# A change to a kernel

A Trainium2 kernel in Tile. Each change is traced through the code before it is run; then its result is given, and at the end why.

## The inputs

From the reference program:

~~~python
D_MODEL = 1024
BATCH = 1
SEQ = 1024
DEPTH = 1
CHUNK = 64
N_META = 16
HEAD_DIM = 64
H_FOX = 8
H_RWKV = 8
W_FOX = H_FOX * HEAD_DIM
W_RWKV = H_RWKV * HEAD_DIM
LORA_W = 64
LORA_A = 64
LORA_G = 128
N_RWKV_IN = 3 * W_RWKV + LORA_W + LORA_A + LORA_G
N_GATES = 2 * D_MODEL
N_IN = 3 * W_FOX + H_FOX + N_RWKV_IN + N_GATES
D_FF = 2816
CONV_W = 3
Q_BLOCK = 128
NORM_EPS = 1e-6
GN_EPS = HEAD_DIM * 1e-5
IN_SPLITS = (W_FOX, 2 * W_FOX, 3 * W_FOX, 3 * W_FOX + H_FOX, 3 * W_FOX + H_FOX + N_RWKV_IN)
RWKV_SPLITS = (W_RWKV, 2 * W_RWKV, 3 * W_RWKV, 3 * W_RWKV + LORA_W, 3 * W_RWKV + LORA_W + LORA_A)
kernel_name = 'hybrid_fox_rwkv7_streaming_block'
_first_inputs = setup_inputs
~~~

The reference program's inputs, by name, type and shape:

~~~text
x: float32 [1, 1024, 1024]
meta_tokens: float32 [16, 1024]
norm_mix: float32 [1, 1024]
norm_ffn: float32 [1, 1024]
w_in: float32 [1, 1024, 5384]
fox_q_norm: float32 [1, 64]
fox_k_norm: float32 [1, 64]
fox_f_bias: float32 [1, 8]
rwkv_shift_mu: float32 [1, 1792]
rwkv_w0: float32 [1, 512]
rwkv_w_up: float32 [1, 64, 512]
rwkv_a0: float32 [1, 512]
rwkv_a_up: float32 [1, 64, 512]
rwkv_g_up: float32 [1, 128, 512]
rwkv_k_k: float32 [1, 512]
rwkv_k_a: float32 [1, 512]
rwkv_r_k: float32 [1, 8, 64]
rwkv_gn_w: float32 [1, 512]
rwkv_gn_b: float32 [1, 512]
w_branch_fox: float32 [1, 512, 1024]
w_branch_rwkv: float32 [1, 512, 1024]
gate_bias: float32 [1, 2048]
w_out: float32 [1, 1024, 1024]
ffn_up: float32 [1, 1024, 5632]
ffn_conv: float32 [1, 3, 5632]
ffn_down: float32 [1, 2816, 1024]
~~~

## The kernel

This version passes the check below. Parts that the changes do not touch are left out, as marked.

~~~python
import math
from contextlib import ExitStack, nullcontext
import concourse.bass as bass
import concourse.tile as tile
from concourse import mybir
F32 = mybir.dt.float32
F32R = mybir.dt.float32r
BF16 = mybir.dt.bfloat16
I32 = mybir.dt.int32
AF = mybir.ActivationFunctionType
ALU = mybir.AluOpType
AX = mybir.AxisListType
PSUM = bass.MemoryType.PSUM
DRAM = bass.MemoryType.DRAM
P = 128
D = 1024
KD = 8
SEQ = 1024
N_META = 16
L = 1040
NCH = 17
LP = NCH * 64
D_FF = 2816
NORM_EPS = 1e-6
GN_EPS = 64 * 1e-5
KAPPA = math.exp(-0.5)
NP_ = 4
T0 = 14
LT = L - T0
CW = [(14, 356), (356, 698), (698, 1040)]
CF = [(16, 356), (356, 698), (698, 1040)]
GS = [4, 4, 4, 4, 3, 3]
CHA = [(0, 348), (348, 696), (696, 1040)]
CV = [(0, 384), (384, 768), (768, 1040)]
G = [(0, 384), (384, 768), (768, 1040)]
NU = 9
_PCOLS = {}
# ... lines 38 to 43 left out
NPAR = _n
class K:
    pass
def constants(S):
    nc, A, cp = S.nc, S.A, S.cp
    par = cp.tile([P, NPAR], F32, name="par")
    nc.sync.dma_start(out=par[:], in_=A["par"])
    S.par = lambda name, i=0: par[:, _PCOLS[name][0] + i:_PCOLS[name][0] + i + 1]
    S.pr = lambda name: par[:, _PCOLS[name][0]:_PCOLS[name][0] + _PCOLS[name][1]]
    S.ident = cp.tile([P, P], F32, name="ident")
    nc.sync.dma_start(out=S.ident[:], in_=A["ident"])
    S.ones = cp.tile([P, P], F32, name="ones")
    nc.vector.memset(S.ones[:], 1.0 / D)
    S.eps = cp.tile([P, 1], F32, name="eps")
    nc.vector.memset(S.eps[:], NORM_EPS)
    S.geps = cp.tile([P, 1], F32, name="geps")
    nc.vector.memset(S.geps[:], GN_EPS)
    S.wc = cp.tile([P, NCH, 4], F32, name="wc")
def constants2(S):
    nc, A, cp = S.nc, S.A, S.cp
    def lin(src, n, a, b):
        t = cp.tile([P, n], F32, name="lin_" + src)
        nc.gpsimd.tensor_scalar(out=t[:], in0=S.pr(src), scalar1=a, scalar2=b, op0=ALU.mult, op1=ALU.add)
        return t
    S.mu1 = lin("mu", 14, -1.0, 1.0)
    S.w0h = lin("w0", 4, 0.5, 0.0)
    S.a0h = lin("a0", 4, 0.5, 0.0)
    S.kah = lin("k_a", 4, 0.5, 0.0)
    S.kab = cp.tile([P, 4], F32, name="kab")
    nc.gpsimd.tensor_scalar(out=S.kab[:], in0=S.pr("k_a"), scalar1=-0.5, scalar2=1.0, op0=ALU.mult, op1=ALU.add)
    S.qg8 = lin("qg", 1, 0.125, 0.0)
    S.bo = cp.tile([P, P], F32, name="bo")
    nc.sync.dma_start(out=S.bo[:], in_=A["bo"])
    S.bo64 = cp.tile([P, P], F32, name="bo64")
    nc.gpsimd.tensor_scalar(out=S.bo64[:], in0=S.bo[:], scalar1=1.0 / 64, scalar2=0.0, op0=ALU.mult, op1=ALU.add)
    S.cmask = cp.tile([P, P], F32, name="cmask")
    nc.sync.dma_start(out=S.cmask[:], in_=A["cmask"])
    amf = S.wp.tile([P, P], F32, name="amf", tag="wf", bufs=3)
    nc.sync.dma_start(out=amf[:], in_=A["amask"])
    S.identb = cp.tile([P, P], BF16, name="identb")
    nc.gpsimd.tensor_copy(out=S.identb[:], in_=S.ident[:])
    S.amask = cp.tile([P, P], BF16, name="amaskb")
    nc.gpsimd.tensor_copy(out=S.amask[:], in_=amf[:])
def stage0(S):
    nc, tc = S.nc, S.tc
    S.xhi = {}
    S.xh = [S.xp.tile([P, L + 2], F32R, name="xh", tag="x") for _ in range(KD)]
    S.xl = [S.xp.tile([P, L + 2], F32R, name="xl", tag="x") for _ in range(KD)]
    for k in range(KD):
        nc.gpsimd.memset(S.xh[k][:, 0:2].bitcast(F32), 0.0)
        nc.gpsimd.memset(S.xl[k][:, 0:2].bitcast(F32), 0.0)
    with tc.tile_pool(name="s0", bufs=1) as p0:
        T = lambda name, bufs, tag=None: p0.tile([P, 384], F32, name=name, tag=tag or name, bufs=bufs)
        xs, w0 = [], []
        for c, (t0, t1) in enumerate(G):
            tl = [p0.tile([P, 2, 384], F32, name="xt", bufs=8) for _ in range(4)]
            for k in range(4):
                nc.sync.dma_start(out=tl[k][:, :, :t1 - t0], in_=S.A["xT"][:, 2 * k:2 * k + 2, t0:t1])
            xs.append([tl[k // 2][:, k % 2] for k in range(KD)])
            if c == 0:
                constants(S)
            if c < 2:
                w0.append(wload(S, S.A["w_rw"][c], KD, p0))
                u = p0.tile([P, 512], F32, name=("lup", "gup")[c])
                nc.sync.dma_start(out=u[:], in_=S.A[("lup", "gup")[c]])
                if c:
                    gup = u
                else:
                    lup = u
            if c == 1:
                constants2(S)
        def stats(c):
            n = G[c][1] - G[c][0]
            xt = xs[c]
            sq = []
            na = 2
            for k in range(KD):
                with tc.issue_after(S.xhi[k].ins) if c == 1 else nullcontext():
                    sq.append(T("sq", 4))
                    nc.scalar.activation(out=sq[k][:, :n], in_=xt[k][:, :n], func=AF.Square)
                    if k >= na:
                        nc.vector.tensor_tensor(out=sq[k % na][:, :n], in0=sq[k % na][:, :n], in1=sq[k][:, :n], op=ALU.add)
            ps = psum(S, "st")
            rsqrt_rows(S, p0, ps, sq[:na], n, S.ones[:, 0:1], 1, eps=NORM_EPS)
            return ps
        def norm(c, ps):
            t0, t1 = G[c]
            n = t1 - t0
            for k in range(KD):
                xt = xs[c][k]
                nc.vector.scalar_tensor_tensor(out=xt[:, :n], in0=xt[:, :n], scalar=S.par("norm_mix", k),
                                               in1=ps[:, :n], op0=ALU.mult, op1=ALU.mult)
                S.xhi[k] = nc.scalar.copy(out=S.xh[k][:, 2 + t0:2 + t1], in_=xt[:, :n])
                eng = nc.vector if k % 2 else nc.gpsimd
                eng.tensor_tensor(out=S.xl[k][:, 2 + t0:2 + t1], in0=xt[:, :n], in1=S.xh[k][:, 2 + t0:2 + t1], op=ALU.subtract)
        def lora(c):
            t0, t1 = G[c]
            n = t1 - t0
            sg, wa = T("sg", 1), T("wa", 1)
            rw_tile(S, 0, sg[:, :n], w0[0], c)
            nc.scalar.activation(out=sg[:, :n], in_=sg[:, :n], func=AF.Tanh, scale=0.5)
            nc.gpsimd.tensor_scalar(out=sg[:, :n], in0=sg[:, :n], scalar1=0.5, scalar2=0.5, op0=ALU.mult, op1=ALU.add)
            rw_tile(S, 1, wa[:, :n], w0[1], c)
            nc.scalar.activation(out=wa[0:64, :n], in_=wa[0:64, :n], func=AF.Tanh)
            for p in range(NP_):
                pc = slice(p * P, (p + 1) * P)
                for i, (l, r) in enumerate(((lup[0:64, pc], wa[0:64, :n]), (lup[64:128, pc], wa[64:128, :n]), (gup[:, pc], sg[:, :n]))):
                    ps = psum(S, "pr")
                    nc.tensor.matmul(ps[:, :n], lhsT=l, rhs=r, start=True, stop=True)
                    o = T("o", 3)
                    if i == 2:
                        nc.scalar.copy(out=o[:, :n], in_=ps[:, :n])
                    else:
                        S.tanh = nc.scalar.activation(out=o[:, :n], in_=ps[:, :n], func=AF.Tanh, scale=0.5, bias=(S.w0h, S.a0h)[i][:, p:p + 1])
                    if i == 0:
                        nc.gpsimd.tensor_scalar(out=o[:, :n], in0=o[:, :n], scalar1=0.5, scalar2=0.5, op0=ALU.mult, op1=ALU.add)
                    nc.sync.dma_start(out=(S.sw_d, S.tha_d, S.g_d)[i][p, :, t0:t1], in_=o[:, :n])
        ps = stats(0)
        norm(0, ps)
        lora(0)
        for c in (1, 2):
            ps = stats(c)
            norm(c, ps)
            lora(c)
    with tc.issue_after(S.tanh.ins):
        S.ld = nc.scalar.preload_act_table_set("natural_log_exp_and_others")
def wload(S, src, kt, pool=None):
    nc = S.nc
    pool = pool or S.wp
    res = []
    for h in range(0, kt, 4):
        n = min(4, kt - h)
        wf = S.wp.tile([P, 4, P], F32, name="wf", tag="wf", bufs=3)
        nc.sync.dma_start(out=wf[:, :n], in_=src[:, h:h + n])
        wh = pool.tile([P, 4, P], F32R, name="wh", tag="wh", bufs=4)
        wl = pool.tile([P, 4, P], F32R, name="wl", tag="wl", bufs=4)
        nc.scalar.copy(out=wh[:, :n], in_=wf[:, :n])
        nc.gpsimd.tensor_tensor(out=wl[:, :n], in0=wf[:, :n], in1=wh[:, :n], op=ALU.subtract)
        for k in range(n):
            res.append((wh[:, k], wl[:, k]))
    return res
def mm3(S, ps, w, x, first=True, last=True):
    nc = S.nc
    n = len(w)
    for k in range(n):
        (wh, wl), (xh, xl) = w[k], x[k]
        nc.tensor.matmul(ps, lhsT=wh, rhs=xh, start=first and k == 0, stop=False)
        nc.tensor.matmul(ps, lhsT=wh, rhs=xl, start=False, stop=False)
        nc.tensor.matmul(ps, lhsT=wl, rhs=xh, start=False, stop=last and k == n - 1)
def xwin(S, c0, n):
    return [(S.xh[k][:, c0:c0 + n], S.xl[k][:, c0:c0 + n]) for k in range(KD)]
def banks(S, **use):
    S.psb.update({k: v.split() for k, v in use.items()})
    S.psn.update({k: 0 for k in use})
def slot(S, tag, name):
    w = 1024 if tag in "SM" else 512
    return S.pp.tile([P, w], F32, name=name, tag=tag, bufs=1)
def psum(S, tag):
    slots = S.psb[tag]
    n = S.psn[tag] % len(slots)
    S.psn[tag] += 1
    t = slots[n]
    if n and slots[n - 1] == t:
        return S.half[tag][:, 512:1024]
    S.half[tag] = slot(S, t, tag)
    return S.half[tag][:, 0:512]
def split(S, pool, src, tag, shape, hi_eng=None, lo_eng=None, bufs=None):
    nc = S.nc
    h = pool.tile(shape, F32R, name=tag + "h", tag=tag + "h", bufs=bufs)
    l = pool.tile(shape, F32R, name=tag + "l", tag=tag + "l", bufs=bufs)
    nc.scalar.copy(out=h[:], in_=src)
    (lo_eng or nc.gpsimd).tensor_tensor(out=l[:], in0=src, in1=h[:], op=ALU.subtract)
    return h, l
def rw_tile(S, mt, z, w, c, tag="mm"):
    nc = S.nc
    mu, mu1 = S.par("mu", mt), S.mu1[:, mt:mt + 1]
    t0, t1 = G[c]
    n = t1 - t0
    ps = psum(S, tag)
    mm3(S, ps[:, :n + 2], w, xwin(S, t0, n + 2))
    nc.scalar.activation(out=z, in_=ps[:, 2:2 + n], func=AF.Identity, scale=mu1)
    nc.vector.scalar_tensor_tensor(out=z, in0=ps[:, 1:1 + n], scalar=mu, in1=z, op0=ALU.mult, op1=ALU.add)
def solve(S, b):
    nc, rp = S.nc, S.rp
    c0, c1 = 6 * b, min(6 * b + 6, NCH)
    n = 8 * (c1 - c0)
    nl = 64 + n
    x = rp.tile([P, 32, 32], F32, name="x", bufs=1)
    nc.gpsimd.memset(x[32:64], 0.0)
    for k in range(2):
        nc.sync.dma_start(out=x[64 * k:64 * k + n].rearrange("p s t -> p (s t)"),
                          in_=S.a_d[k, c0:c1].rearrange("c h s t -> (c h) (s t)"))
    S.at[b] = at = rp.tile([P, 24, 64], F32, name="at", bufs=2)
    hv = lambda d, e: d[c0:c1, e::2].rearrange("c h s t -> s (c h) t")
    for e in range(2):
        nc.sync.dma_start(out=at[64 * e:64 * e + 32, :n // 2, 32:64], in_=hv(S.a_d[2], e))
        nc.gpsimd.memset(at[64 * e + 32:64 * e + 64, :n // 2, 0:32], 0.0)
    nc.gpsimd.memset(x[:nl].rearrange("p s t -> p (s t)")[:, 0:1024:33], 1.0)
    tmp = rp.tile([P, 240], F32, name="xm", bufs=1)
    yield 1.0
    for s in range(1, 31):
        m = 31 - s
        tv = tmp[:nl, :s * m].rearrange("p (i t) -> p i t", i=s)
        nc.vector.tensor_tensor(out=tv, in0=x[:nl, :s, s:s + 1].broadcast_to([nl, s, m]),
                                in1=x[:nl, s:s + 1, s + 1:].broadcast_to([nl, s, m]), op=ALU.mult)
        nc.vector.tensor_tensor(out=x[:nl, :s, s + 1:], in0=x[:nl, :s, s + 1:], in1=tv, op=ALU.add)
# ... lines 250 to 258 left out
    hs = rp.tile([P, 24, 32], F32, name="hs", bufs=1)
    for e in range(2):
        nc.vector.transpose(out=hs[64 * e:64 * e + 32, :n // 2], in_=at[64 * e:64 * e + 32, :n // 2, 0:32])
    for f in range(0, n // 2, 12):
        m = min(12, n // 2 - f)
        ps = psum(S, "sv")
# ... lines 265 to 270 left out
        for e in range(2):
            z = 64 * e + 32
            (nc.vector.tensor_copy if e else nc.scalar.copy)(out=hs[z:z + 32, f:f + m], in_=pv[z:z + 32, :m])
    yield 1.5
    for f in range(0, n // 2, 12):
        m = min(12, n // 2 - f)
        ps = psum(S, "sv")
# ... lines 278 to 283 left out
        for e in range(2):
            a = 64 * e
            (nc.vector.tensor_copy if e else nc.scalar.copy)(out=at[a:a + 32, f:f + m, 32:64], in_=pv[a:a + 32, :m])
    yield 1.5
def prep(S, p1):
    nc, tc = S.nc, S.tc
    U = lambda name: p1.tile([P, 390], F32, name=name, tag="u", bufs=NU)
    ZW = (384, 384, 320)
    v3 = lambda t, nc_: t[:, :64 * nc_].rearrange("p (c t) -> p c t", t=64)
    mask = S.smask
    def proj(p, i):
        w = wload(S, S.A["w_rw"][2 + 3 * p + i], KD)
        for c, (t0, t1) in enumerate(G):
            z = S.zs[p, i, c] = p1.tile([P, ZW[c]], F32, name=("zk", "zr", "zv")[i], tag=f"z{c}", bufs=4)
            rw_tile(S, 2 + 3 * p + i, z[:, :t1 - t0], w, c, "pr")
            if c == 2:
                nc.gpsimd.memset(z[:, 272:320], 0.0)
            yield 4.3
    def unit(p, c):
# ... lines 303 to 306 left out
        N = 64 * nch
        c0 = t0 // 64
        zk, zr, zv = [S.zs.pop((p, i, c)) for i in range(3)]
        sw, tha = [p1.tile([P, 384], F32, name=nm, tag="st", bufs=4) for nm in ("sw", "tha")]
# ... lines 311 to 329 left out
        ar = p1.tile([P, 6, P], F32, name="ar", bufs=1)
        bk = p1.tile([P, 6, P], F32, name="bk", bufs=1)
        ps = psum(S, "pr")
        nc.tensor.matmul(ps[:, :n], lhsT=S.bo[:], rhs=kk[:, :n], start=True, stop=True)
        ss, inv, tn = U("ss"), U("inv"), U("tn")
# ... lines 335 to 358 left out
        nc.vector.scalar_tensor_tensor(out=rk[:, :n], in0=zr[:, :n], scalar=S.par("r_k", p), in1=kf[:, :n], op0=ALU.mult, op1=ALU.mult)
        ps = psum(S, "pr")
        nc.tensor.matmul(ps[:, :n], lhsT=S.bo[:], rhs=rk[:, :n], start=True, stop=True)
        bon = U("bon")
        nc.vector.tensor_tensor(out=bon[:, :n], in0=ps[:, :n], in1=zv[:, :n], op=ALU.mult)
        nc.sync.dma_start(out=S.bon_d[p, :, t0:t1], in_=bon[:, :n])
        ps = psum(S, "pr")
        nb = N // P
        for j in range(-(-N // P)):
# ... lines 368 to 377 left out
        am = p1.tile([P, 2, 6, 2, 64], F32, name="am", bufs=1)
        for b0 in range(0, nch, 3):
            nb = min(3, nch - b0)
            ps = [psum(S, "pr") for _ in range(2)]
            for j in range(nb):
                for e in range(2):
# ... lines 384 to 401 left out
        for b0 in range(0, nch, 3):
            nb = min(3, nch - b0)
            bw = U("bw")
            nc.gpsimd.tensor_tensor(out=bw[:, :nb * P].rearrange("p (c t) -> p c t", t=P), in0=bk[:, b0:b0 + nb, :],
                                    in1=S.wc[:, c0 + b0:c0 + b0 + nb, p].unsqueeze(2).broadcast_to([P, nb, P]), op=ALU.mult)
            ps = psum(S, "pr")
            for j in range(nb):
                nc.tensor.transpose(ps[:, j * P:(j + 1) * P], bw[:, j * P:(j + 1) * P], S.ident[:])
# ... lines 410 to 414 left out
    S.zs = {}
# ... lines 416 to 426 left out
def rw_load(S, c):
    nc, rp = S.nc, S.rp
    uv = [rp.tile([P, 4, 64], F32, name=f"uv{e}", bufs=2) for e in range(2)]
# ... lines 430 to 434 left out
    w1, am = [rp.tile([P, 8, 64], F32, name=nm, bufs=2) for nm in ("w1", "am")]
# ... lines 436 to 441 left out
    bkt = rp.tile([P, 4, P], F32, name="bkt", bufs=2)
    nc.sync.dma_start(out=bkt[:], in_=S.bkt_d[c].rearrange("s (q k) -> s q k", k=P))
    return uv, w1, am, ar, bkt
def rw_chain(S, c):
    nc, rp = S.nc, S.rp
    if c == 0:
        S.ld_c = rw_load(S, 0)
    uv, w1, am, ar, bkt = S.ld_c
    if c < NCH - 1:
        S.ld_c = rw_load(S, c + 1)
    z, zn = S.zb[c % 2], S.zb[(c + 1) % 2]
    at = S.at[c // 6][:, 4 * (c % 6):4 * (c % 6) + 4]
    H = [(h, h // 2, h % 2, slice(64 * (h % 2), 64 * (h % 2) + 64)) for h in range(8)]
# ... lines 455 to 458 left out
    pt = rp.tile([P, 4, 64], F32, name="pt", bufs=1)
    nc.scalar.copy(out=pt[:], in_=pv)
    zw = rp.tile([P, 4, 64], F32, name="zw", bufs=1)
# ... lines 462 to 480 left out
    py = quads(psum(S, "ch"))
    for q in range(4):
        for h, _, e, r in H[2 * q:2 * q + 2]:
            nc.tensor.matmul(py[r, q, :], lhsT=z[e][:, q, :], rhs=ar[e][:, q, :], start=True, stop=False)
        for h, _, e, r in H[2 * q:2 * q + 2]:
            nc.tensor.matmul(py[r, q, :], lhsT=uv[e][:, q, :], rhs=am[:, h, :], start=False, stop=True)
    yt = rp.tile([P, 4, 64], F32, name="yt", bufs=1)
# ... lines 488 to 491 left out
def forget(S, ap):
    nc = S.nc
    wf = S.wp.tile([P, 8, 8], F32, name="wfg", tag="wf", bufs=3)
    nc.sync.dma_start(out=wf[:], in_=S.A["w_f"])
    w = S.wp.tile([P, 8, 64], F32R, name="wfh", tag="wh", bufs=4)
# ... lines 497 to 500 left out
    T = lambda nm, tag: ap.tile([P, n], F32, name=nm, tag=tag, bufs=1)
    fl, l, e, cr = T("fl", "k20"), T("l", "k10"), T("e", "k21"), T("cr", "k11")
    for t in (fl, l, cr):
        nc.gpsimd.memset(t[:] if t is not cr else t[:, 0:2], 0.0)
    C = [(slice(32 * c, 32 * c + 8), t0, t1) for c, (t0, t1) in enumerate(CHA)]
    for r, t0, t1 in C:
        ps = psum(S, "mm")
        for k in range(KD):
            for x in (S.xh, S.xl):
                nc.tensor.matmul(ps[0:40, :t1 - t0], lhsT=w[:, k, 0:40], rhs=x[k][:, t0 + 2:t1 + 2],
                                 start=k == 0 and x is S.xh, stop=k == KD - 1 and x is S.xl)
        nc.scalar.activation(out=fl[r, :t1 - t0], in_=ps[0:8, :t1 - t0], func=AF.Identity, bias=S.par("f_b")[0:8])
        nc.scalar.copy(out=l[r, :t1 - t0], in_=ps[32:40, :t1 - t0])
    nc.vector.tensor_tensor(out=fl[:], in0=fl[:], in1=l[:], op=ALU.add)
    w = T("w", "avt")
    nc.scalar.activation(out=e[:], in_=fl[:], func=AF.Abs)
    with S.tc.issue_after(S.ld.ins):
        nc.scalar.activation(out=e[:], in_=e[:], func=AF.Exp, scale=-1.0)
    nc.vector.tensor_scalar(out=w[:], in0=e[:], scalar1=1.0, scalar2=None, op0=ALU.add)
    nc.scalar.activation(out=l[:], in_=w[:], func=AF.Ln)
    nc.vector.scalar_tensor_tensor(out=e[:], in0=w[:], scalar=-1.0, in1=e[:], op0=ALU.add, op1=ALU.subtract)
    nc.vector.reciprocal(out=w[:], in_=w[:])
    nc.vector.tensor_tensor(out=e[:], in0=e[:], in1=w[:], op=ALU.mult)
    nc.vector.tensor_tensor(out=l[:], in0=l[:], in1=e[:], op=ALU.subtract)
    nc.vector.scalar_tensor_tensor(out=l[:], in0=fl[:], scalar=0.0, in1=l[:], op0=ALU.min, op1=ALU.subtract)
    nc.gpsimd.memset(w[:], 1.0)
    nc.vector.tensor_tensor_scan(out=e[:], data0=w[:], data1=l[:], initial=0.0, op0=ALU.mult, op1=ALU.add)
    nc.scalar.copy(out=cr[32:40, 0:1], in_=e[0:8, n - 1:n])
    nc.scalar.copy(out=cr[64:72, 0:1], in_=e[0:8, n - 1:n])
    nc.scalar.copy(out=cr[64:72, 1:2], in_=e[32:40, n - 1:n])
    nc.vector.tensor_scalar(out=e[:], in0=e[:], scalar1=cr[:, 0:1], scalar2=cr[:, 1:2], op0=ALU.add, op1=ALU.add)
    nc.vector.tensor_scalar(out=e[:], in0=e[:], scalar1=-1.0, scalar2=None, op0=ALU.mult)
    fh = ap.tile([P, n], F32R, name="fh", tag="k11", bufs=1)
    nc.scalar.copy(out=fh[:], in_=e[:])
    nc.vector.tensor_tensor(out=l[:], in0=e[:], in1=fh[:], op=ALU.subtract)
    for i, t in enumerate((fh[:].bitcast(F32), l[:])):
        for r, t0, t1 in C:
            nc.sync.dma_start(out=S.f_d[:, i, t0:t1], in_=t[r, :t1 - t0])
def rsqrt_rows(S, pool, ps, sq, n, ind, w, eps):
    nc = S.nc
    nb = -(-n // P)
    while n % nb:
        nb += 1
    m = n // nb
    o = 496
    for j in range(nb):
        for i, q in enumerate(sq):
            nc.tensor.matmul(ps[:m, o + w * j:o + w * j + w], lhsT=q[:, j * m:j * m + m], rhs=ind, start=i == 0, stop=i == len(sq) - 1)
    W = w * nb
    vt, yt, tt = [pool.tile([P, 8], F32, name=nm, bufs=2) for nm in ("rv", "ry", "rt")]
    v, y, t = vt[:m, :W], yt[:m, :W], tt[:m, :W]
    nc.vector.tensor_scalar(out=v, in0=ps[:m, o:o + W], scalar1=eps, scalar2=None, op0=ALU.add)
    nc.vector.tensor_scalar(out=y.bitcast(I32), in0=v.bitcast(I32), scalar1=-0.5, scalar2=1597463007.0, op0=ALU.mult, op1=ALU.add)
    for _ in range(4):
        nc.vector.tensor_tensor(out=t, in0=v, in1=y, op=ALU.mult)
        nc.vector.scalar_tensor_tensor(out=t, in0=t, scalar=-0.5, in1=y, op0=ALU.mult, op1=ALU.mult)
        nc.vector.scalar_tensor_tensor(out=y, in0=t, scalar=1.5, in1=y, op0=ALU.add, op1=ALU.mult)
    for j in range(nb):
        for i in range(w):
            r = P // w
            l = yt[:m, w * j + i:w * j + i + 1].broadcast_to([m, r])
            nc.tensor.matmul(ps[i * r:(i + 1) * r, j * m:(j + 1) * m], lhsT=l, rhs=S.ident[:m, :m], start=True, stop=True)
def newton_rsqrt(nc, r, v, eps, tmp):
    nc.vector.tensor_tensor(out=tmp, in0=r, in1=r, op=ALU.mult)
    nc.vector.scalar_tensor_tensor(out=tmp, in0=v, scalar=eps, in1=tmp, op0=ALU.add, op1=ALU.mult)
    nc.vector.tensor_scalar(out=tmp, in0=tmp, scalar1=-0.5, scalar2=1.5, op0=ALU.mult, op1=ALU.add)
    nc.vector.tensor_tensor(out=r, in0=r, in1=tmp, op=ALU.mult)
def inv_root(S, r, v, bias=0.0):
    with S.tc.issue_after(S.ld.ins):
        S.nc.scalar.activation(out=r, in_=v, func=AF.Ln, bias=bias)
        S.nc.scalar.activation(out=r, in_=r, func=AF.Exp, scale=-0.5)
def qk_chunk(S, ap, w, gain, t0, t1, newton):
    nc = S.nc
    n = t1 - t0
    ps = psum(S, "mm")
    mm3(S, ps[:, :n], w, xwin(S, t0 + 2, n))
    raw = ap.tile([P, 348], F32, name="raw", bufs=2)
    nc.scalar.copy(out=raw[:, :n], in_=ps[:, :n])
    sq = ap.tile([P, 348], F32, name="sq", bufs=1)
    nc.scalar.activation(out=sq[:, :n], in_=ps[:, :n], func=AF.Square)
    pm = psum(S, "o")
    nc.tensor.matmul(pm[:, :n], lhsT=S.bo64[:], rhs=sq[:, :n], start=True, stop=True)
    r = ap.tile([P, 348], F32, name="rq", bufs=1)
    inv_root(S, r[:, :n], pm[:, :n], S.eps[:])
    if newton:
        newton_rsqrt(nc, r[:, :n], pm[:, :n], NORM_EPS, ap.tile([P, 348], F32, name="rq2", tag="sq", bufs=1)[:, :n])
    nc.vector.scalar_tensor_tensor(out=raw[:, :n], in0=raw[:, :n], scalar=gain, in1=r[:, :n], op0=ALU.mult, op1=ALU.mult)
    return raw
def attention(S, ap, p):
    nc = S.nc
    wv = wload(S, S.A["w_qkv"][3 * p + 2], KD)
    vt = ap.tile([P, 9, P], F32, name="avt", bufs=1)
    for b0, (t0, t1) in zip((0, 3, 6), CV):
        ps = psum(S, "mm")
        mm3(S, ps[:, :t1 - t0], wv, xwin(S, t0 + 2, t1 - t0))
        v = ap.tile([P, 384], F32, name="v", bufs=1)
        nc.scalar.copy(out=v[:, :t1 - t0], in_=ps[:, :t1 - t0])
        ps = psum(S, "t")
        for j in range(3):
            rows = min(P, t1 - t0 - j * P)
            nc.tensor.transpose(ps[:rows, j * P:(j + 1) * P], v[:, j * P:j * P + rows], S.ident[:])
        nb = 3 if rows == P else 2
        nc.vector.tensor_copy(out=vt[:, b0:b0 + nb], in_=ps[:, :nb * P].rearrange("p (b t) -> p b t", t=P))
        if nb < 3:
# ... lines 605 to 607 left out
    k1 = [ap.tile([P, L], F32R, name=f"k1{e}", bufs=1) for e in range(2)]
    k2 = [ap.tile([66, L], F32R, name=f"k2{e}", bufs=1) for e in range(2)]
# ... lines 610 to 621 left out
    def queries(ch):
# ... lines 623 to 625 left out
        q1 = [ap.tile([P, 348], F32R, name=f"q1{e}", bufs=3) for e in range(2)]
        q2 = [S.q2[ch][e] for e in range(2)]
        for e in range(2):
# ... lines 629 to 631 left out
            if e == 0:
                nc.gpsimd.tensor_tensor(out=q1[e][64:128, :n], in0=qn[r, :n], in1=q2[e][0:64, :n], op=ALU.subtract)
            else:
                nc.scalar.copy(out=q1[e][64:128, :n], in_=qn[r, :n])
                nc.gpsimd.tensor_tensor(out=q1[e][64:128, :n], in0=qn[r, :n], in1=q1[e][64:128, :n], op=ALU.subtract)
        return q1, q2
    order = (2, 1, 0) if p == NP_ - 1 else (0, 1, 2)
    qs = []
    for ch in order:
        qs.append(queries(ch))
        yield 4.2
    for i, ch in enumerate(order):
        t0, t1 = CHA[ch]
        of = ap.tile([P, 348], F32, name="of", bufs=2)
# ... lines 646 to 648 left out
def q_block(S, ap, b, t0, q1, q2, k1, k2, vt, of):
    nc = S.nc
    q0 = b * 116
    W = min(q0 + 116, L)
    nq = W - q0
    qs = slice(q0 - t0, q0 - t0 + nq)
    if W <= 512:
        pieces = [(0, W, 0)]
    else:
        c = {4: 256, 5: 384}.get(b, 512)
        pieces = [(0, c, 0), (c, min(W, c + 512), 512)]
# ... lines 660 to 662 left out
    mx = ap.tile([P, 2, 3], F32, name="mx", bufs=2) if nls > 1 else None
    nm = ap.tile([P, 2], F32, name="nm", bufs=2)
    ls = ap.tile([P, 2, 3], F32, name="ls", bufs=2)
    linv = ap.tile([P, 2], F32, name="linv", bufs=2)
    if ext:
        pe = psum(S, "o")
    pair = slot(S, "SM"[b % 2], "s") if npc == 1 else None
    pb = []
    for e in range(2):
        sc = pair[:, 512 * e:512 * e + 512] if pair is not None else slot(S, "SM"[e], "s")[:]
        out = [(sc[:nq, c:c + z - a], a, z) for a, z, c in pieces]
        if ext:
            z = pieces[-1][1]
            out.append((pe[:nq, 16 * e:16 * e + W - z], z, W))
        for i, (ps, a, z) in enumerate(out):
# ... lines 678 to 680 left out
            if m0 < z:
                nc.tensor.matmul(ps[:, m0 - a:], lhsT=S.identb[:nq, :nq], rhs=S.amask[:nq, m0 - q0:z - q0], start=False, stop=True)
            nc.vector.tensor_reduce(out=(mx[:nq, e, i:i + 1] if nls > 1 else nm[:nq, e:e + 1]), in_=ps, axis=AX.X, op=ALU.max,
                                    negate=nls == 1)
        if nls > 1:
            nc.vector.tensor_reduce(out=nm[:nq, e:e + 1], in_=mx[:nq, e, :nls], axis=AX.X, op=ALU.max, negate=True)
        pbe = [ap.tile([P, 528], F32, name=f"pb{e}{b % 2 if npc == 1 else i}", bufs=1) for i in range(npc)]
        for i, (ps, a, z) in enumerate(out):
# ... lines 689 to 693 left out
    if nls > 1:
        nc.vector.tensor_reduce(out=mx[:nq, :, 0], in_=ls[:nq, :, :nls], axis=AX.X, op=ALU.add)
        nc.vector.reciprocal(out=linv[:nq], in_=mx[:nq, :, 0])
    else:
        nc.vector.reciprocal(out=linv[:nq], in_=ls[:nq, :, 0])
    po = psum(S, "o")
# ... lines 700 to 703 left out
    for i, (a, z, _) in enumerate(pieces):
        if i == npc - 1:
            z = W
        for g0 in range(a, z, 256):
# ... lines 708 to 713 left out
            pt = ap.tile([P, 4, 116], F32, name="apt", bufs=3)
            S.ev += 1
            cp = nc.vector.tensor_copy if S.ev % 2 else nc.scalar.copy
            full = sum(r == P for r in rows)
            pv = ps[:, :464].rearrange("p (b t) -> p b t", t=116)
# ... lines 719 to 728 left out
    lb = ap.tile([P, 116], F32, name="lb", bufs=1)
# ... lines 730 to 732 left out
def merge_streams(streams):
    st = [list(x) for x in streams]
    now = 0.0
    while st:
        i = min(range(len(st)), key=lambda i: st[i][0])
        try:
            st[i][0] += st[i][1] * next(st[i][2])
        except StopIteration:
            st.pop(i)
            continue
        t = min(x[0] for x in st)
        if t > now:
            yield t - now
            now = t
def gates(S):
    nc = S.nc
    for m in range(16):
        w = wload(S, S.A["w_gate"][m], KD)
        for t0, t1 in CW:
            ps = psum(S, "gate")
            mm3(S, ps[:, :342], w, xwin(S, t0 + 2, 342))
            sg = S.cp.tile([P, 342], F32, name="sg", bufs=2)
            nc.scalar.activation(out=sg[:], in_=ps[:, :342], func=AF.Identity, bias=S.par("gate_b", m))
            nc.sync.dma_start(out=S.sg_d[m, :, t0 - T0:t1 - T0], in_=sg[:])
            yield 3.8
def group_norm(S, c):
    nc, op = S.nc, S.op
    T = lambda name, bufs: op.tile([P, 342], F32, name=name, bufs=bufs)
    t0, t1 = CW[c]
    o0, o1 = t0 - T0, t1 - T0
    for p in range(NP_):
        y, bon, g = T("y", 2), T("bon", 2), T("g", 2)
        nc.sync.dma_start(out=y[:], in_=S.y_d[p, :, t0:t1])
        nc.sync.dma_start(out=bon[:], in_=S.bon_d[p, :, t0:t1])
        nc.sync.dma_start(out=g[:], in_=S.g_d[p, :, t0:t1])
        ps = psum(S, "gn")
        nc.tensor.matmul(ps[:, :342], lhsT=S.bo64[:], rhs=y[:], start=True, stop=True)
        nc.vector.tensor_tensor(out=y[:], in0=y[:], in1=ps[:, :342], op=ALU.subtract)
        sq = T("sq", 1)
        nc.scalar.activation(out=sq[:], in_=y[:], func=AF.Square)
        ps = psum(S, "gn")
        nc.tensor.matmul(ps[:, :342], lhsT=S.bo64[:], rhs=sq[:], start=True, stop=True)
        r = T("r", 1)
        inv_root(S, r[:], ps[:, :342], S.geps[:])
        newton_rsqrt(nc, r[:], ps[:, :342], GN_EPS, sq[:])
        nc.vector.tensor_tensor(out=y[:], in0=y[:], in1=r[:], op=ALU.mult)
        nc.scalar.activation(out=y[:], in_=y[:], func=AF.Identity, scale=S.par("gn_w", p), bias=S.par("gn_b", p))
        nc.gpsimd.tensor_tensor(out=y[:], in0=y[:], in1=bon[:], op=ALU.add)
        nc.vector.tensor_tensor(out=y[:], in0=y[:], in1=g[:], op=ALU.mult)
        nc.scalar.copy(out=S.orw[p][0][:, o0:o1], in_=y[:])
        nc.gpsimd.tensor_tensor(out=S.orw[p][1][:, o0:o1], in0=y[:], in1=S.orw[p][0][:, o0:o1], op=ALU.subtract)
        yield 2.0
def stage12(S):
    nc, tc = S.nc, S.tc
    banks(S, mm="S S M M", st="t o", pr="A B", t="t", o="o")
    p1_cm = tc.tile_pool(name="p1", bufs=1, side="right")
    p1 = p1_cm.__enter__()
    S.smask = p1.tile([P, 384], BF16, name="smask")
    nc.gpsimd.memset(S.smask[:], 1.0)
    nc.gpsimd.memset(S.smask[:].rearrange("p (c t) -> p c t", t=64)[:, :, 0:1], 0.0)
    stage0(S)
    banks(S, mm="S M")
    S.op = S.rp = None
    S.ev = 0
    def att():
        with tc.tile_pool(name="a", bufs=1) as ap:
            forget(S, ap)
            yield 12
            S.q2 = [[ap.tile([66, 348], F32R, name=f"q2{i}{e}") for e in range(2)] for i in range(3)]
            for i in range(3):
                for e in range(2):
                    nc.gpsimd.memset(S.q2[i][e][64:66, :].bitcast(F32), 1.0)
            for p in range(NP_):
                yield from attention(S, ap, p)
        S.op_cm = tc.tile_pool(name="op", bufs=1)
        S.op = S.op_cm.__enter__()
        S.orw = [[S.op.tile([P, LT], F32R, name="orw", bufs=8) for _ in range(2)] for _ in range(4)]
        banks(S, gate="S S M M", gn="t o", ch="A B", sv="A B")
    def rec():
        yield from prep(S, p1)
        p1_cm.__exit__(None, None, None)
        with tc.tile_pool(name="r", bufs=1, side="right") as rp:
            S.rp = rp
            banks(S, sv="A", ch="A", gate="B")
            if S.op is not None:
                banks(S, gate="S S M M", ch="A B", sv="A B")
            two = lambda nm: [[rp.tile([P, 4, 64], F32, name=f"{nm}{i}{e}") for e in range(2)] for i in range(2)]
            S.zb, S.arb = two("zb"), two("arb")
            for e in range(2):
                nc.gpsimd.memset(S.zb[0][e][64 * e:64 * e + 64], 0.0)
                for i in range(2):
                    nc.gpsimd.memset(S.arb[i][e][64 - 64 * e:128 - 64 * e], 0.0)
            S.at = {}
            yield from solve(S, 0)
            nxt = iter(())
            for c in range(NCH):
                if c % 6 == 0:
                    yield from nxt
                    nxt = solve(S, c // 6 + 1) if c < 12 else iter(())
                for t in rw_chain(S, c):
                    yield t
                    for _ in range(2):
                        next(nxt, None)
                if c in (5, 10, 16):
                    while S.op is None:
                        yield 1.0
                    yield from group_norm(S, (5, 10, 16).index(c))
        S.of_cm = tc.tile_pool(name="of", bufs=1, side="right")
        S.ofp = S.of_cm.__enter__()
        fox_load(S)
    def gat():
        while S.rp is None:
            yield 1.0
        yield from gates(S)
    for _ in merge_streams([(0.0, 1.0, att()), (0.0, 1.2, rec()), (0.0, 1.0, gat())]):
        pass
def fox_load(S):
    nc, op = S.nc, S.ofp
    S.ofox = ofox = [[op.tile([P, LT], F32R, name="ofx", tag="ofx", bufs=8) for _ in range(2)] for _ in range(4)]
    for t0, t1 in CW[::-1]:
        for p in range(NP_):
            o0, o1 = t0 - T0, t1 - T0
            y = op.tile([P, 342], F32, name="y", bufs=4)
            nc.sync.dma_start(out=y[:], in_=S.of_d[p, :, t0:t1])
            nc.scalar.copy(out=ofox[p][0][:, o0:o1], in_=y[:])
            eng = nc.gpsimd if p % 4 == 3 else nc.vector
            eng.tensor_tensor(out=ofox[p][1][:, o0:o1], in0=y[:], in1=ofox[p][0][:, o0:o1], op=ALU.subtract)
def stage3(S):
    nc, tc = S.nc, S.tc
    banks(S, mm="S S M M t o A")
    op = S.ofp
    T = lambda name, bufs=1: op.tile([P, 342], F32, name=name, tag=name, bufs=bufs)
    S.mg = []
    sgs = {}
    def branch(m, br):
        wb = wload(S, S.A["w_br"][8 * br + m], 4)
        if len(S.mg) <= m and (m, 1 - br, 0) in sgs:
            S.mg.append([S.xp.tile([P, LT], F32R, name=nm, tag="x") for nm in ("mh", "ml")])
        for c, (t0, t1) in enumerate(CW):
            o = slice(t0 - T0, t1 - T0)
            ot = (S.ofox, S.orw)[br]
            sg = sgs[m, br, c] = T("sg", 12)
            nc.sync.dma_start(out=sg[:], in_=S.sg_d[8 * br + m, :, o])
            nc.scalar.activation(out=sg[:], in_=sg[:], func=AF.Tanh, scale=0.5)
            ps = psum(S, "mm")
            mm3(S, ps[:, :342], wb, [(ot[k][0][:, o], ot[k][1][:, o]) for k in range(4)])
            nc.vector.scalar_tensor_tensor(out=sg[:], in0=sg[:], scalar=1.0, in1=ps[:, :342],
                                           op0=ALU.add, op1=ALU.mult)
            mf = sgs.get((m, 1 - br, c))
            if mf is not None:
                h, l = S.mg[m]
                nc.vector.tensor_tensor(out=mf[:], in0=mf[:], in1=sg[:], op=ALU.add)
                nc.scalar.activation(out=h[:, o], in_=mf[:], func=AF.Copy, scale=0.5)
                nc.vector.scalar_tensor_tensor(out=l[:, o], in0=mf[:], scalar=0.5, in1=h[:, o], op0=ALU.mult, op1=ALU.subtract)
    for m, br in [(0, 0), (1, 0), (0, 1), (1, 1)] + [(m, br) for m in range(2, KD) for br in range(2)]:
        branch(m, br)
    S.of_cm.__exit__(None, None, None)
    S.op_cm.__exit__(None, None, None)
def stage4(S):
    nc, tc = S.nc, S.tc
    banks(S, mm="S S M M t", st="o A B")
    S.h2 = [S.mp.tile([P, LT], F32, name="h2", tag="h", bufs=8) for _ in range(KD)]
    S.x2 = [[S.mp.tile([P, LT], F32R, name="x2", tag="x2", bufs=16) for _ in range(2)] for _ in range(KD)]
    with tc.tile_pool(name="p4", bufs=1) as p4:
        def norm(c, st):
            t0, t1 = CW[c]
            s = slice(t0 - T0, t1 - T0)
            for m in range(KD):
                x = p4.tile([P, 342], F32, name="x", bufs=3)
                nc.vector.scalar_tensor_tensor(out=x[:], in0=S.h2[m][:, s], scalar=S.par("norm_ffn", m), in1=st[:, :342], op0=ALU.mult, op1=ALU.mult)
                h, l = S.x2[m]
                nc.scalar.copy(out=h[:, s], in_=x[:])
                (nc.gpsimd if m in (3, 7) else nc.vector).tensor_tensor(out=l[:, s], in0=x[:], in1=h[:, s], op=ALU.subtract)
        for cs in ((0, 1), (2,)):
            acc = {}
            for m in range(KD):
                w = wload(S, S.A["w_out"][m], KD)
                for c in cs:
                    t0, t1 = CW[c]
                    s = slice(t0 - T0, t1 - T0)
                    xt = p4.tile([P, 342], F32, name="xt", bufs=3)
                    nc.sync.dma_start(out=xt[:], in_=S.A["xT"][:, m, t0:t1])
                    ps = psum(S, "mm")
                    mm3(S, ps[:, :342], w, [(a[:, s], b[:, s]) for a, b in S.mg])
                    nc.vector.tensor_tensor(out=S.h2[m][:, s], in0=ps[:, :342], in1=xt[:], op=ALU.add)
                    sq = p4.tile([P, 342], F32, name="sq", bufs=2) if m else None
                    if m == 0:
                        sq = acc[c] = p4.tile([P, 342], F32, name="acc", bufs=2)
# ... lines 921 to 923 left out
            for c in cs:
                st = psum(S, "st")
                rsqrt_rows(S, p4, st, [acc[c][:]], 342, S.ones[:, 0:1], 1, eps=NORM_EPS)
                norm(c, st)
def stage5(S):
    nc, tc = S.nc, S.tc
    banks(S, mm="S S M M t", dn="o A B")
    with tc.tile_pool(name="p5", bufs=1) as p5:
        def conv(w, mt, a, z, name):
            n = z - a
            c0 = a - 2 - T0
            ps = psum(S, "mm")
            mm3(S, ps[:, :n + 2], w, [(h[:, c0:c0 + n + 2], l[:, c0:c0 + n + 2]) for h, l in S.x2])
            cw = lambda j: S.par("conv", 44 * j + mt)
            t = p5.tile([P, 344], F32, name=name, bufs=2)
            nc.scalar.activation(out=t[:, :n], in_=ps[:, 0:n], func=AF.Identity, scale=cw(0))
            nc.vector.scalar_tensor_tensor(out=t[:, :n], in0=ps[:, 1:1 + n], scalar=cw(1), in1=t[:, :n], op0=ALU.mult, op1=ALU.add)
            nc.vector.scalar_tensor_tensor(out=t[:, :n], in0=ps[:, 2:2 + n], scalar=cw(2), in1=t[:, :n], op0=ALU.mult, op1=ALU.add)
            return t
        def up(kt):
            wg = wload(S, S.A["w_up"][kt], KD)
            wv = wload(S, S.A["w_up"][22 + kt], KD)
            gh = S.xp.tile([P, SEQ], F32R, name="gh", tag="x")
            gl = S.xp.tile([P, SEQ], F32R, name="gl", tag="x")
            for a, z in CF:
# ... lines 949 to 955 left out
                nc.gpsimd.tensor_tensor(out=gl[:, s], in0=g[:, :n], in1=gh[:, s], op=ALU.subtract)
            return gh, gl
        def down(gi, gs, last):
            k0 = sum(GS[:gi])
            for m in range(KD):
                w = wload(S, S.A["w_down"][m, :, k0:k0 + GS[gi]], GS[gi])
                for a in (0, 512):
                    ps = psum(S, "dn")
                    mm3(S, ps[:], w, [(h[:, a:a + 512], l[:, a:a + 512]) for h, l in gs])
                    hs = S.h2[m][:, 2 + a:2 + a + 512]
                    nc.vector.tensor_tensor(out=hs, in0=hs, in1=ps[:], op=ALU.add)
                    if last:
                        nc.sync.dma_start(out=S.outT[m][:, a:a + 512], in_=hs)
        pend = None
        kt = 0
        for gi, n in enumerate(GS):
            gs = []
            for i in range(n):
                gs.append(up(kt))
                kt += 1
                if i == 0 and pend is not None:
                    down(gi - 1, pend, False)
            pend = gs
        down(len(GS) - 1, pend, True)
def build(tc, A, outs):
    S = K()
    S.nc = nc = tc.nc
    S.tc, S.A = tc, A
    with ExitStack() as ctx:
        cp = ctx.enter_context(tc.tile_pool(name="cst", bufs=1))
        dp = ctx.enter_context(tc.tile_pool(name="dram", bufs=1, space=DRAM))
        S.wp = ctx.enter_context(tc.tile_pool(name="w", bufs=1))
        S.xp = ctx.enter_context(tc.tile_pool(name="x", bufs=16))
        S.cp = cp
        S.ar_d = dp.tile([NCH, P, 4, 64], F32, name="ar_d")
        S.w1_d = dp.tile([NCH, P, 8, 64], F32, name="w1_d")
        S.am_d = dp.tile([NCH, P, 8, 64], F32, name="am_d")
        S.a_d = dp.tile([3, NCH, 8, 32, 32], F32, name="a_d")
        S.x_d = dp.tile([2, NCH, 8, 32, 32], F32, name="x_d")
        S.bkt_d = dp.tile([NCH, P, 512], F32, name="bkt_d")
        S.v_d = dp.tile([LP, 512], F32, name="v_d")
        S.g_d = dp.tile([4, P, L], F32, name="g_d")
        S.bon_d = dp.tile([4, P, L], F32, name="bon_d")
        S.sw_d = dp.tile([4, P, L], F32, name="sw_d")
        S.tha_d = dp.tile([4, P, L], F32, name="tha_d")
        S.y_d = dp.tile([4, P, L], F32, name="y_d")
        S.sg_d = dp.tile([16, P, LT], F32, name="sg_d")
        S.f_d = dp.tile([8, 2, L], F32, name="f_d")
        S.of_d = dp.tile([4, P, L], F32, name="of_d")
        S.outT = outs
        S.psb, S.psn, S.half = {}, {}, {}
        S.pp = ctx.enter_context(tc.tile_pool(name="ps", bufs=1, space=PSUM))
        stage12(S)
        stage3(S)
        S.mp = ctx.enter_context(tc.tile_pool(name="mf", bufs=1))
        stage4(S)
        stage5(S)
def layout(inp):
    import numpy as np
    g = {k: np.asarray(v) for k, v in inp.items()}
    o = {}
    h = np.concatenate([g["meta_tokens"], g["x"][0]], 0)
    o["xT"] = np.ascontiguousarray(h.T.reshape(KD, P, L).transpose(1, 0, 2))
    w_in = g["w_in"][0]
    def mt(w):
        k, m = w.shape
        return np.ascontiguousarray(w.reshape(k // P, P, m // P, P).transpose(2, 1, 0, 3))
    rw = w_in[:, 1544:1544 + 1792]
    mu = g["rwkv_shift_mu"][0]
    order = [slice(1664, 1792), slice(1536, 1664)]
    for p in range(4):
        order += [slice(512 + p * P, 512 + (p + 1) * P), slice(p * P, (p + 1) * P), slice(1024 + p * P, 1024 + (p + 1) * P)]
    o["w_rw"] = mt(np.concatenate([rw[:, s] for s in order], 1))
    par = np.zeros((P, NPAR), np.float32)
    def put(name, a):
        c, w = _PCOLS[name]
        par[:a.shape[0], c:c + w] = a
    cols = lambda v: v.reshape(-1, P).T
    put("norm_mix", cols(g["norm_mix"][0]))
    put("norm_ffn", cols(g["norm_ffn"][0]))
    put("mu", np.stack([mu[s] for s in order], 1))
    put("qg", np.concatenate([g["fox_q_norm"][0]] * 2)[:, None])
    put("kg", np.concatenate([g["fox_k_norm"][0]] * 2)[:, None])
    for nm, key in (("w0", "rwkv_w0"), ("a0", "rwkv_a0"), ("k_k", "rwkv_k_k"), ("k_a", "rwkv_k_a"),
                    ("gn_w", "rwkv_gn_w"), ("gn_b", "rwkv_gn_b"), ("gate_b", "gate_bias")):
        put(nm, cols(g[key][0]))
    put("r_k", cols(g["rwkv_r_k"][0].reshape(-1)))
    put("conv", g["ffn_conv"][0].reshape(3, 44, P).transpose(2, 0, 1).reshape(P, 132))
    put("f_b", g["fox_f_bias"][0][:, None])
    o["par"] = par
    o["lup"] = np.ascontiguousarray(np.concatenate([g["rwkv_w_up"][0], g["rwkv_a_up"][0]], 0))
    o["gup"] = np.ascontiguousarray(g["rwkv_g_up"][0])
    o["ident"] = np.eye(P, dtype=np.float32)
    bo = np.zeros((P, P), np.float32)
# ... lines 1050 to 1054 left out
    cm[:, :64] = np.tile(i[:, None] < i[None], (2, 1))
    cm[:, 64:] = np.tile(i[:, None] <= i[None], (2, 1))
# ... lines 1057 to 1064 left out
    o["w_down"] = mt(g["ffn_down"][0])
    return o
def kernel(**inputs):
    import numpy as _np
# ... lines 1069 to 1075 left out
    for name, a in arrays.items():
        feed[f"in_{name}_dram"] = a
        aps[name] = nc.dram_tensor(f"in_{name}_dram", a.shape, _mybir.dt.from_np(a.dtype), kind="ExternalInput").ap()
    out = nc.dram_tensor("out_0_dram", (KD, P, SEQ), _mybir.dt.float32, kind="ExternalOutput").ap()
# ... lines 1080 to 1082 left out
    got = r.results[0]["out_0_dram"]
    return _np.ascontiguousarray(got.reshape(D, SEQ).T)[None]
~~~

## The check

Each version is built for the chip and then run in the instruction-level simulator with its race detector on. The run must end, and the outputs must be finite and agree with the reference within bounds. A version can fail by a data race, a semaphore race, a deadlock, NaN or inf, wrong values, a read of memory that it has not written, or a refusal by the build. The simulator fills memory that was never written with NaN and refuses most reads of bytes that still belong to an earlier tile. Tile gives a tile its slot at its first write; tiles of one tag take their slots in the order in which the code first writes them, while other ready work may be reordered; a deadlock over slots is found when the kernel is built.

## Change 1, to the kernel above

~~~diff
--- before.py
+++ after.py
@@ -116,7 +116,7 @@
             n = G[c][1] - G[c][0]
             xt = xs[c]
             sq = []
-            na = 2
+            na = 4 if c == 0 else 2
             for k in range(KD):
                 with tc.issue_after(S.xhi[k].ins) if c == 1 else nullcontext():
                     sq.append(T("sq", 4))
@@ -148,9 +148,9 @@
             for p in range(NP_):
                 pc = slice(p * P, (p + 1) * P)
                 for i, (l, r) in enumerate(((lup[0:64, pc], wa[0:64, :n]), (lup[64:128, pc], wa[64:128, :n]), (gup[:, pc], sg[:, :n]))):
-                    ps = psum(S, "pr")
+                    ps = psum(S, "lr")
                     nc.tensor.matmul(ps[:, :n], lhsT=l, rhs=r, start=True, stop=True)
-                    o = T("o", 3)
+                    o = T("o", 5)
                     if i == 2:
                         nc.scalar.copy(out=o[:, :n], in_=ps[:, :n])
                     else:
@@ -198,11 +198,15 @@
 def slot(S, tag, name):
     w = 1024 if tag in "SM" else 512
     return S.pp.tile([P, w], F32, name=name, tag=tag, bufs=1)
+def hold(S):
+    S.held = {f"{t}{i}": tile[:, 512 * i:512 * i + 512] for t in "SM" for tile in [slot(S, t, "held" + t)] for i in range(2)}
 def psum(S, tag):
     slots = S.psb[tag]
     n = S.psn[tag] % len(slots)
     S.psn[tag] += 1
     t = slots[n]
+    if t in S.held:
+        return S.held[t]
     if n and slots[n - 1] == t:
         return S.half[tag][:, 512:1024]
     S.half[tag] = slot(S, t, tag)
@@ -551,7 +555,7 @@
     v, y, t = vt[:m, :W], yt[:m, :W], tt[:m, :W]
     nc.vector.tensor_scalar(out=v, in0=ps[:m, o:o + W], scalar1=eps, scalar2=None, op0=ALU.add)
     nc.vector.tensor_scalar(out=y.bitcast(I32), in0=v.bitcast(I32), scalar1=-0.5, scalar2=1597463007.0, op0=ALU.mult, op1=ALU.add)
-    for _ in range(4):
+    for _ in range(3):
         nc.vector.tensor_tensor(out=t, in0=v, in1=y, op=ALU.mult)
         nc.vector.scalar_tensor_tensor(out=t, in0=t, scalar=-0.5, in1=y, op0=ALU.mult, op1=ALU.mult)
         nc.vector.scalar_tensor_tensor(out=y, in0=t, scalar=1.5, in1=y, op0=ALU.add, op1=ALU.mult)
@@ -784,14 +788,16 @@
         yield 2.0
 def stage12(S):
     nc, tc = S.nc, S.tc
-    banks(S, mm="S S M M", st="t o", pr="A B", t="t", o="o")
+    hold(S)
+    banks(S, mm="S0 S1", st="t o", lr="M0 M1")
     p1_cm = tc.tile_pool(name="p1", bufs=1, side="right")
     p1 = p1_cm.__enter__()
     S.smask = p1.tile([P, 384], BF16, name="smask")
     nc.gpsimd.memset(S.smask[:], 1.0)
     nc.gpsimd.memset(S.smask[:].rearrange("p (c t) -> p c t", t=64)[:, :, 0:1], 0.0)
     stage0(S)
-    banks(S, mm="S M")
+    S.held = {}
+    banks(S, mm="S M", pr="A B", t="t", o="o")
     S.op = S.rp = None
     S.ev = 0
     def att():
@@ -1003,7 +1009,7 @@
         S.f_d = dp.tile([8, 2, L], F32, name="f_d")
         S.of_d = dp.tile([4, P, L], F32, name="of_d")
         S.outT = outs
-        S.psb, S.psn, S.half = {}, {}, {}
+        S.psb, S.psn, S.half, S.held = {}, {}, {}, {}
         S.pp = ctx.enter_context(tc.tile_pool(name="ps", bufs=1, space=PSUM))
         stage12(S)
         stage3(S)
~~~

### Trace

**Step 1. Hunks in diff order.**
- `na = 4 if c == 0 else 2`: the number of accumulator tiles of tag `sq` (pool `s0`) for chunk 0.
- `psum(S, "lr")` replaces `"pr"` in `lora`; `T("o", 5)` replaces `T("o", 3)`, two more [128, 384] fp32 slots.
- `hold(S)` makes two PSUM tiles on tags `S` and `M`, each 1024 wide, and views `S0`, `S1`, `M0`, `M1`; `psum` returns such a view when the slot name is in `S.held`.
- `range(3)` in `rsqrt_rows`: one Newton round fewer, for stage 0 and stage 4.
- `stage12`: calls `hold`, sets `mm="S0 S1"`, `lr="M0 M1"`, and after `stage0` empties `S.held` and sets `pr`, `t`, `o`.
- `build`: `S.held` begins as `{}`.

**Step 2. The `sq` ring before the change.** The tile call is `sq.append(T("sq", 4))`, and `T` passes `tag=tag or name, bufs=bufs`, so tag `sq` has four slots. The passing code has `na = 2`. Tiles 0 and 1 stay live until the matmuls of `rsqrt_rows(S, p0, ps, sq[:na], ...)`. Tiles 2 and 3 are each read once by `tensor_tensor(out=sq[k % na]..., in1=sq[k]...)` and then end. Tile 4 takes the slot of tile 2, tile 5 that of tile 3, and so on to tile 7. Two slots are held and two rotate, so it proceeds.

**Step 3. The `sq` ring after the change, chunk 0, by hand.** `na` is 4.
- k = 0, 1, 2, 3: the Square activation writes tiles 0 to 3, which take slots 0 to 3. `if k >= na` is false, so no add is issued.
- k = 4: tile 4 is first written by `nc.scalar.activation(out=sq[k][:, :n], ...)`. It needs a slot of tag `sq`, and all four are taken.
- k = 4, add: `out=sq[0], in0=sq[0], in1=sq[4]`. This is a later accessor of tile 0.
- k = 5, 6, 7: likewise tiles 1, 2, 3 are accessed with tiles 5, 6, 7.
- After the loop the matmuls read `sq[:4]`, that is tiles 0 to 3.

Question: can any of tiles 0 to 3 be released before tile 4 is written? A tile is released after all of its accessors. Tile 0 has the add with tile 4 and the `rsqrt_rows` matmul after it. Tiles 1, 2 and 3 have adds with tiles 5, 6 and 7, which are first written after tile 4 in their tag's order, and matmuls besides. So tile 4 waits for a release, and every release waits for tile 4 directly or through its successors. The cycle is closed.

**Step 4. Ways out of that cycle.** Could another call enlarge the ring? In pool `s0` the only `sq` calls are this one, with 4; the `sq` of `qk_chunk`, `group_norm` and stage 4 belong to other pools. Could reordering help? Other ready work may move, but no order lets tile 4 be written first without a slot, and tiles of one tag go in code order. `issue_after` applies only to `c == 1`, so it plays no part. The first call is `ps = stats(0)`, so the stall is reached on every schedule. Finding: a slot deadlock, which the builder detects.

**Step 5. The `lr` views and `hold`.** `hold` calls `slot(S, "S", "heldS")` and `slot(S, "M", "heldM")`: 1024 fp32 is two 2 KiB banks each, so S, M, t, o, A and B sum to 8 banks. `S0` and `S1` lie in different banks. In `lora(0)`, trips 0, 1, 2 of `lr` give `M0`, `M1`, `M0`; trip 11 gives `M1`. Each matmul has `start=True`, and reuse of `M0` is a write after the read by the activation, which the tile's access history orders. `mm` alternates `S0` and `S1` through `rw_tile`. The Trainium skill page on PSUM says a `first_mm` matmul clears bits only in its own bank, so a group in one half leaves the other alone. No fault here.

**Step 6. Names and lifetime.** Stage 0 asks for `st`, `mm` and `lr` only, all set by the new `banks` call. `st` names `t` and `o`, absent from the held keys `S0`, `S1`, `M0`, `M1`, so it falls through to `slot`. After `stage0`, `S.held = {}` and `mm="S M"` make fresh tiles, which wait for the held tiles' last accessors; those accessors all precede them. `pr` is set before `prep` is run by `merge_streams`. Closed.

**Step 7. Newton rounds.** The integer seed errs by about 3.4 %. Rounds give about 1.7e-3, then 4.5e-6, then about 3e-11, under fp32 rounding. Three rounds suffice; values do not change noticeably.

**Step 8. Space.** The two `o` slots add 3072 bytes. Known bytes during stage 0, with modest padding:
- pool `x`: 16 × 4192 = 67072.
- pool `w`: 6144 + 16384 = 22528.
- constants, with `sg`: about 7200.
- `p1`: 17408 + 14112 + 6144 + 6144 + 6144 + 768 = 50720.
- `s0`: 24576 + 16384 + 4096 + 6144 + 3072 + 7680 + 192 = 62144.

The sum is 209664 against about 212992 bytes (208 KiB, from the Trainium skill page on SBUF), some 3.3 KB spare. Parts of `unit` are left out and could hold further tags, so the total is not certain; the printed lines show no overflow.

**Step 9. Weighing.** The PSUM views, names and Newton count close. The space question stays only as a small residual for a build refusal. The `sq` ring is certain on every schedule: four live accumulators fill four slots while the fifth tile must be written before any is freed. The forecast is a deadlock over slots at build time, met in chunk 0 of stage 0.

Verdict before the run: it deadlocks (chance of passing: 3 in 100).

### Result

The version deadlocked.

~~~text
DeadlockException: Deadlock detected!
Tile sq_222 (needed by I-223, InstActivation from kernel.py::123) is waiting for a slot of tag 'sq' (without tag= or offset=, a tile's tag is its name) of pool 's0' (bufs=4); all of that tag's slots are held by sq_214, sq_216, sq_218, sq_220.
Tile xt_206 (needed by I-210, InstDMACopy from kernel.py::101) is waiting for a slot of tag 'xt' (without tag= or offset=, a tile's tag is its name) of pool 's0' (bufs=8); all of that tag's slots are held by xt_127, xt_128, xt_129, xt_130, xt_160, xt_161, xt_162, xt_163.
Tile wh_977 (needed by I-979, InstTensorCopy from kernel.py::180) is waiting for a slot of tag 'wh' (without tag= or offset=, a tile's tag is its name) of pool 'w' (bufs=4); all of that tag's slots are held by wfh_765, wh_862, wh_868, wh_971.
Tile wf_1147 (needed by I-1148, InstDMACopy from kernel.py::177) is waiting for a slot of tag 'wf' (without tag= or offset=, a tile's tag is its name) of pool 'w' (bufs=3); all of that tag's slots are held by wf_1014, wf_1020, wf_975.
If the tiles on a line above must be live at the same time, raise bufs= for their tag or give some of them another tag.
  line 1086, in kernel: with _tile.TileContext(nc, schedule_with_timeline_sim=True) as tc:
~~~

## Trying a fix

Step 3 found this fault: `sq_222` is the fifth square of chunk 0, and the holders `sq_214`, `sq_216`, `sq_218`, `sq_220` are its four accumulators under `bufs=4`. A repair that keeps `na = 4` must give tile 4 a slot outside those; tag `o` has five idle ones.

~~~diff
--- before.py
+++ after.py
@@ -120,5 +120,5 @@
             for k in range(KD):
                 with tc.issue_after(S.xhi[k].ins) if c == 1 else nullcontext():
-                    sq.append(T("sq", 4))
+                    sq.append(T("sq", 4) if c or k < na else T("sq", 5, "o"))
                     nc.scalar.activation(out=sq[k][:, :n], in_=xt[k][:, :n], func=AF.Square)
                     if k >= na:
~~~

Squares 4 to 7 of chunk 0 take four of the five `o` slots, and each ends at its add; `lora(0)` first writes `o` later in code order, so no wait runs backwards. All these tiles are [128, 384] fp32, so the pool does not grow. What remains is the change's own risk: the held PSUM views, which the deadlock hid. Passing is likely. Chance of passing: 88 in 100.

The patched version passed the check.

The pass confirms that the fifth square needed a slot outside the four held ones, and the check found no second fault behind it; the patched version was not run on a chip. The patch cures the fault and keeps `na = 4` for chunk 0. It gives up the separation of tags: `lora(0)` may reuse an `o` slot only after a square's add. `T("sq", 5)` is another place to mend, at 1536 bytes more, and was not run.

## Why change 1 failed

A tag has `bufs` slots, and a slot returns only after all accessors of its tile; tiles of one tag are first written in code order. The rule comes from the settled behaviour of Tile and from the message. Before the change the same Square and add lines were protected by `na = 2`, which held two slots of tag `sq` and left two to rotate.

On a chip. The build stops while the instructions are being ordered, so no program exists and nothing reaches a chip.

The trace in hindsight. The forecast was right. Step 3 decided it, and step 4 closed the ways out. The space sum of step 8 recounts to 209664 bytes, about 3,200 under about 212,800.

Step 8 rested on an estimate for the constants, whose `par` width is left out, and on the left-out parts of `unit`. The patched version keeps the four accumulators of chunk 0, the five `o` slots, the held views and three Newton rounds, and passes the check. That bears out the conclusions of steps 5 to 8 together for the simulator; no run tested one of them alone, and the error figures of step 7 were not measured.

To carry over. When a change raises how many tiles of one tag stay live as accumulators, count them against that tag's `bufs` and require at least one more slot for the tile being added in, in that tag or in another one whose slots come free without waiting for these accumulators.
